# A change to a kernel

A Trainium2 kernel in raw Bass. Each change is traced through the code before it is run; then its result is given, and at the end why.

## The inputs

From the reference program:

~~~python
D_MODEL = 1024
BATCH = 1
SEQ = 256
DEPTH = 2
HEAD_DIM = 64
GDN_WIDTH = 3 * D_MODEL // 8
CONV_WIDTH = D_MODEL // 4
FOX_WIDTH = D_MODEL - GDN_WIDTH - CONV_WIDTH
MIX_WIDTH = GDN_WIDTH + CONV_WIDTH + FOX_WIDTH
GDN_HEADS = GDN_WIDTH // HEAD_DIM
FOX_HEADS = FOX_WIDTH // HEAD_DIM
GDN_SHORT_CONV = 4
GDN_CHUNK = 64
CONV_KERNEL = 31
FOX_BLOCK = 128
FFN_DENSE = ((8 * D_MODEL // 3 + 127) // 128) * 128
N_EXPERTS = 8
TOP_K = 2
FFN_EXPERT = 7 * D_MODEL // 2
MOE_BLOCK = 128
N_DENSE = (DEPTH + 1) // 2
N_MOE = DEPTH // 2
DEEPNORM_ALPHA = (2 * DEPTH) ** 0.25
DEEPNORM_BETA = (8 * DEPTH) ** -0.25
LN_EPS = 1e-5
NORM_EPS = 1e-6
IN_SIZES = (GDN_WIDTH, GDN_WIDTH, GDN_WIDTH, GDN_HEADS, GDN_HEADS, GDN_WIDTH,
            2 * CONV_WIDTH,
            FOX_WIDTH, FOX_WIDTH, FOX_WIDTH, FOX_HEADS)
IN_COLS = sum(IN_SIZES)
GRID_W = 64
CTX_LEN = 256
N_MIXERS = 4
Q_BLOCK = 128
ROPE_BASE = 10000.0
EPS = 1e-6
NEG_INF = -1e30
GQA_HEADS = 16
GQA_KV_HEADS = 4
def setup_inputs(seed=0):
    out = dict(first_inputs(seed))
    for name, value in second_inputs(seed + 1).items():
        if name != "x":
            out[name + "_2"] = value
    return out
def setup_inputs(seed=0):
    import zlib
    import numpy as np
    out = dict(_drawn_inputs(seed))
    spreads = {}
    factors = {'mix_scale': 3.266,
     'gdn_norm_w': 4.116,
     'cnv_dw_b': 5.077,
     'cnv_ln_g': 4.997,
     'cnv_ln_b': 8.0,
     'norm1_g_2': 8.0,
     'norm2_g_2': 6.481,
     'ffn_conv_b_2': 7.099,
     'gqa_q_norm_g_2': 8.0,
     'gqa_k_norm_g_2': 8.0,
     'mla_q_norm_g_2': 8.0,
     'mla_kv_norm_g_2': 8.0,
     'final_norm_g_2': 2.787}
    for name, (base, spread) in spreads.items():
        noise = np.random.default_rng([zlib.crc32(name.encode()), seed]).standard_normal(out[name].shape)
        drawn = base * np.exp(spread * noise) if base else spread * noise
        out[name] = jnp.asarray(drawn.astype(out[name].dtype))
    for name, factor in factors.items():
        out[name] = (out[name] * factor).astype(out[name].dtype)
    return out
~~~

## The kernel

This version passes the check below. Parts that the changes do not touch are left out, as marked.

~~~python
from contextlib import ExitStack
import numpy as np
import concourse.bass as bass
from concourse import mybir
P = 128
F32 = mybir.dt.float32
ALU = mybir.AluOpType
ACT = mybir.ActivationFunctionType
AX = mybir.AxisListType.X
D = 1024
T = 256
TT = T // P
KD = D // P
# ... lines 14 to 18 left out
KF = F1 // P
NE = 8
FE = 3584
KE = FE // P
# ... lines 23 to 26 left out
SLOT = 16
RING = 6
NBANK = 4
STAGES_A = [("in0", 25, 8), ("out0", 8, 8), ("up0", 2 * KF, 8), ("down0", 8, KF), ("in1", 25, 8), ("out1", 8, 8)]
# ... lines 31 to 37 left out
CK = 4
MOE_SLOTS = (2 * KE * KD + KD * KE) // SLOT
NDVE = 10
# ... lines 41 to 47 stand in the diff
    for array, group in (("a", STAGES_A), ("b", STAGES_B)):
        at = 0
        for name, n, k in group:
            size[name] = n, k
            source[name] = array, at
            at += -(-n * k // SLOT)
        source[array] = at
    tile, slot, src, free = {}, {}, [], []
    t = done = 0
    for name in ORDER:
# ... lines 58 to 74 stand in the diff
    ups = [(part, i) for part in range(NPART) for i in range(PK)]
    out = []
    for n, ph in enumerate(ups):
# ... lines 78 to 83 left out
CHUNKS = [(ph, st) for ph, n in enumerate(PH_CHUNKS) for st in range(n)]
# ... lines 85 to 95 left out
def columns(parts):
    at, out = 0, {}
# ... lines 98 to 116 left out
def build(nc, ws_a, ws_moe, ws_b, xT, ctxT, cT, pvec, prow, wsmall, wrouter, cst_d, out):
    with ExitStack() as ctx:
        sems = {}
        def sem(name):
            if name not in sems:
                sems[name] = ctx.enter_context(nc.semaphore(name))
            return sems[name]
        def sb(name, shape, dtype=F32):
            return ctx.enter_context(nc.sbuf_tensor(name, shape, dtype))
        ring = sb("ring", [P, RING * SLOT * P])
        X = sb("X_sb", [P, 2, KD, T])
        Y = sb("Y", [P, 2, KD, T])
        MIX = sb("MIX", [P, 2, KD, T])
# ... lines 130 to 136 left out
        mod = sb("mod", [P, 2, 48, 2])
        small = sb("small", [P, 640])
        P0 = ctx.enter_context(nc.psum_tensor("P0", [P, NBANK, 512], F32))
        P1 = ctx.enter_context(nc.psum_tensor("P1", [P, NBANK, 512], F32))
        P1f = P1[:, :, :].rearrange("p b c -> p (b c)")
        def arena_at(at, n):
            return arena[:, at:at + n]
        def c_(name, n=P):
            return cst[:, CST[name]:CST[name] + n]
        def v_(name, j=0, n=1):
            return pv[:, PV[name] + j:PV[name] + j + n]
# ... lines 148 to 150 left out
        x1, y1, mix1 = X[:, 1], Y[:, 1], MIX[:, 1]
# ... lines 152 to 180 left out
        def half(ap, h):
# ... lines 182 to 211 left out
        over = route[:, 64:120].rearrange("p (e k) -> p e k", e=NE)
        past = route[:, 120:240].rearrange("p (b e) -> p b e", b=NDYN)
        owner = route[:, 240:255]
        state = sb("state", [P, 3, P])
        csil = Mf[:, 1536:1792].rearrange("p (k c) -> p k c", c=32)
        ADR = arena_at(3584, 1024).rearrange("p (b c) -> p b c", b=2)
        rstd = sb("rstd", [P, 512])
        foxV = arena_at(11520, 768).rearrange("p (t c) -> p t c", t=TT)
        SC = arena_at(0, 1024).rearrange("p (b c) -> p b c", b=4)
        foxP = arena_at(1024, 1536).rearrange("p (b c) -> p b c", b=6)
# ... lines 222 to 263 left out
        SQH = arena_at(0, 4096).rearrange("p (k c) -> p k c", k=KD)
        ln_eps, rms_eps = stat[:, 20:21], stat[:, 21:22]
        neg_gain = {name: small[:, 544 + 8 * j:552 + 8 * j] for j, name in enumerate(("lmg0", "lfg0", "lmg1", "lfg1"))}
        YN = Mf[:, 0:2048].rearrange("p (k t) -> p k t", k=KD)
# ... lines 268 to 271 left out
            def take(self, name, n=1):
                self.taken[name] = self.taken.get(name, 0) + n
                self.eng.wait_ge(sem(name), self.taken[name])
# ... lines 275 to 279 left out
        def tile_ready(eng, i):
            eng.wait_ge(sem("tile_done"), i + 1)
        def evac(i, b):
            return sem(f"evacuated{b}")
        def tile_out(ins, i):
            ins.then_inc(sem(f"evacuated{i % NBANK}"), 1)
        def wait_out(eng, i):
            eng.wait_ge(sem(f"evacuated{i % NBANK}"), i // NBANK + 1)
# ... lines 288 to 308 left out
        def bc(ap, shape):
            return ap.to_broadcast(shape)
        block = ctx.enter_context(nc.Block())
        @block.sync
        def _(sp):
            def slot_dma(pos, src):
                return sp.dma_start(ring[:, pos * SLOT * P:(pos + 1) * SLOT * P], src)
            def stream(n):
                if n >= RING:
                    name, count = FREE[n - RING]
                    sp.wait_ge(sem(name), count)
                array, i = SOURCE[n]
                slot_dma(n % RING, (ws_a if array == "a" else ws_b)[i]).then_inc(sem(f"weights{n % RING}"), 16)
            sp.dma_start(X[:, 1], xT).then_inc(sem("x_in"), 16)
            sp.dma_start(cst[:, :], cst_d).then_inc(sem("consts_in"), 16)
            sp.dma_start(pv[:, :], pvec).then_inc(sem("params_in"), 16)
            sp.dma_start(pr[:, :, :], prow).then_inc(sem("rows_in"), 16)
            sp.dma_start(wsm[:, :, :, :], wsmall).then_inc(sem("small_in"), 16)
            sp.dma_start(wrt[:, :, :], wrouter).then_inc(sem("router_in"), 16)
            sp.dma_start(cvec[:, :, :], cT).then_inc(sem("c_in"), 16)
            for n in range(SLOT0["moe"]):
                stream(n)
            sp.wait_ge(sem("tile_done"), TILE["out1"] + 8)
            for c in range(NCH):
                ph, st = CHUNKS[c]
                part, i = PHASES[ph]
                if c == 1:
                    sp.wait_ge(sem("x_even"), 12)
                    sp.wait_ge(sem("x_odd"), 12)
                if c >= 2:
                    chunk_over(sp, c - 2)
                to = mring[c % 2].rearrange("p (e h c) -> p e h c", e=NE, h=2)
                for h in range(2):
                    if i < PK:
                        src = ws_up[up_index(ph), h, :, :, st * CK * P:(st + 1) * CK * P]
                    else:
                        t = (2 * (i - PK) + h) * KE + PK * part
                        src = ws_dn[2 * KE * KD // SLOT + t // SLOT, :, :, t % SLOT * P:(t % SLOT + CK) * P]
                    sp.dma_start(to[:, :, h], src).then_inc(sem(f"moe_w{c % 2}"), 16)
            for n in range(SLOT0["moe"], len(SOURCE)):
                i = n - SLOT0["moe"]
                if i < RING:
# ... lines 351 to 354 left out
                    slot_dma(n % RING, ws_b[SOURCE[n][1]]).then_inc(sem(f"weights{n % RING}"), 16)
                    if i == RING - 1:
                        sp.wait_ge(sem("combined"), KD)
                        sp.dma_start(X[:, 0], ctxT).then_inc(sem("ctx_in"), 16)
                else:
                    stream(n)
            for t in range(TT):
                sp.wait_ge(sem("out_ready"), t + 1)
                sp.dma_start(out[t * P:(t + 1) * P, :], Yf[:, t * D:(t + 1) * D]).then_inc(sem("stored"), 16)
            sp.wait_ge(sem("stored"), 16 * TT)
        @block.tensor
        def _(pe):
            C = Count(pe, "pe_own")
            def weights(n):
                pe.wait_ge(sem(f"weights{n % RING}"), 16 * (n // RING + 1))
            def blockap(n, j):
                at = (n % RING) * SLOT * P + j * P
                return ring[:, at:at + P]
            def linear_part(name, m, k, rhs, n, at, upto, ready=None):
                i = TILE[name] + m
                if at == 0 and i >= NBANK:
                    pe.wait_ge(sem(f"evacuated{i % NBANK}"), i // NBANK)
# ... lines 377 to 385 left out
                if upto == k:
                    ins.then_inc(sem("tile_done"), 1)
            def linear(name, tiles, k, rhs, n, first=0, ready=None):
                for m in range(first, first + tiles):
                    linear_part(name, m, k, rhs, n, 0, k, ready if m == first else None)
# ... lines 391 to 397 left out
            def x_wait(k):
# ... lines 399 to 403 left out
            def variance():
                for k in range(KD):
                    if k % 2 == 0:
# ... lines 407 to 413 stand in the diff
                        wait_out(pe, TILE[name] + m - 1)
# ... lines 415 to 421 stand in the diff
                if k == KD - 1:
                    ins.then_inc(sem("rms_sum"), 1)
            def linear_squared(name, k, rhs, n, ready=None):
                for m in range(KD):
                    linear(name, 1, k, rhs, n, first=m, ready=None if m else ready)
# ... lines 427 to 474 left out
            for l in range(2):
                for t in range(TT):
                    for k in range(KD):
                        if l and t == 0:
                            x_wait(k)
# ... lines 480 to 482 left out
                def tiles_in(a, b):
                    linear(f"in{l}", b - a, KD, lambda k: x1[:, k, :], T, first=a)
# ... lines 485 to 502 left out
                def chunks(lhs, rhs, i, h):
                    for r in range(6):
                        g = 2 * r + h
                        for c in (0, HD):
                            ins = nc.tensor.matmul(P1[c:c + HD, 2 * i + h, r * HD:(r + 1) * HD],
# ... lines 508 to 533 stand in the diff
                for h in range(2):
                    ins = nc.tensor.matmul(P1[:, h, 0:384], c_("blk"), half(YD, h), start=True, stop=True)
                ins.then_inc(sem("decay_sums"), 1)
                tiles_in(3, 5)
# ... lines 538 to 578 left out
                for b in range(NBANK):
                    wait_out(pe, TILE[f"in{l}"] + 24 - b)
                C.take("gram_read", 2)
                for j in range(6):
                    ins = nc.tensor.transpose(P1[:, 2 + j // 3, j % 3 * P:(j % 3 + 1) * P],
                                              foxvf[:, j % 3, j // 3 * P:(j // 3 + 1) * P], c_("ident"))
# ... lines 585 to 588 left out
                for lev in range(1, 6):
                    C.take("level_in")
                    for h in range(2):
# ... lines 592 to 598 stand in the diff
                        C.take("inv_y_read")
                        if lev < 5:
                            chunks(g3(XT), g3(YB), 1, h).then_inc(sem("inv_step"), 1)
                        chunks(g3(YB), g3(XT), 0, h).then_inc(sem("inv_step"), 1)
                    if lev == 5:
                        C.take("conv_out")
# ... lines 605 to 613 stand in the diff
                        C.take("ln_sq")
                    chunks(g3(XT), vb, 1, h).then_inc(sem("u_new"), 1)
# ... lines 616 to 627 left out
                for n in range(4):
# ... lines 629 to 635 left out
                    for hp in range(3):
                        ins = nc.tensor.matmul(P1[c:c + HD, 1, hp * P:(hp + 1) * P], FM[:, 3, hp * 2 + t, c:c + HD],
# ... lines 638 to 644 stand in the diff
                            hp, tg, par = g // 4, (g // 2) % 2, g % 2
                            if tg == t:
# ... lines 647 to 677 stand in the diff
                        for k in range(KD):
                            if t == 0:
                                x_wait(k)
                            ins = nc.tensor.matmul(P1[:, 0, 8 * t:8 * t + 8], x1[:, k, t * P:(t + 1) * P], wrt[:, k, :],
# ... lines 682 to 684 left out
                    for t in range(TT):
                        for k in range(KD):
# ... lines 687 to 692 stand in the diff
                    nc.tensor.matmul(P1[:, 1, 8:16], c_("ones"), picks[:, 0], start=False, stop=True)
                    nc.tensor.matmul(P1[:, 1, 16:24], c_("ones"), picks[:, 0], start=True, stop=False)
# ... lines 695 to 700 stand in the diff
                    for n, (k, at, w) in enumerate(GATHERS):
                        if n >= 8:
                            C.take(f"gathered{n % 2}")
                        for t in range(TT):
                            ins = nc.tensor.matmul(acc8(n % 8)[:, 0:w], XTM[:, t, k * P:(k + 1) * P], SEL[:, t, at:at + w],
# ... lines 706 to 718 left out
                    for c in range(NCH):
                        ph, st = CHUNKS[c]
                        part, i = PHASES[ph]
                        last = ends_phase(c)
# ... lines 723 to 741 left out
                        ins.then_inc(sem("rows_done" if last else "fixed_done"), 1)
# ... lines 743 to 782 left out
            for k in range(KD):
                x_wait(k)
            for k in range(KD):
                square_of(k, 2 * T)
            for l in range(2):
# ... lines 788 to 791 left out
                if l == 0:
# ... lines 793 to 796 left out
                    def head_rot(m):
                        C.take("head_normed")
                        src = Q2[:, 1, m] if m < 8 else K2[:, 1, m - 8]
# ... lines 800 to 810 left out
                    wait_out(pe, TILE["gin"] + 13)
                    wait_out(pe, TILE["gin"] + 12)
# ... lines 813 to 815 left out
                            ins = nc.tensor.transpose(P1f[:, i * P:(i + 1) * P], VF2[:, m, t * P:(t + 1) * P], c_("ident"))
# ... lines 817 to 827 left out
                else:
# ... lines 829 to 834 left out
                    wait_out(pe, TILE["min"] + 5)
                    nc.tensor.matmul(P1[:, 2, 0:T], c_("rot96"), KR[:, T:2 * T], start=True, stop=True)\
                        .then_inc(sem("krope_rot"), 1)
                    def q_rot(h):
                        wait_out(pe, TILE["uq"] + h)
# ... lines 840 to 843 left out
                    def v_flip(h):
                        wait_out(pe, TILE["ukv"] + h)
# ... lines 846 to 881 left out
        def _(act):
# ... lines 883 to 887 left out
            def attention(pairs, src, pb, ptb):
                n = len(pairs)
                for p in range(n + 2):
# ... lines 891 to 896 left out
                    if p >= 2:
                        w = pairs[p - 2][2] * P
                        for i in range(2):
# ... lines 900 to 902 left out
                            a.activation(ptb[:, (2 * (p - 2) + i) % 4, 0:w], P0[:, 2 + i, 0:w], ACT.Copy)\
                                .then_inc(sem("probsT"), 1)
                A.take("heads_out", 2)
            def root(ap):
                A.take("inverse_var")
# ... lines 908 to 914 stand in the diff
                                 ACT.Square).then_inc(sem("ln_sq"), 1)
# ... lines 916 to 921 stand in the diff
                        .then_inc(sem("x_even"), 1)
            def squares(name, segs):
                for k in range(KD):
                    if name:
                        wait_out(act, TILE[name] + k)
                    else:
                        A.take("x_odd" if k % 2 else "x_even")
                    src, dst = (X[:, :, k], SQH[:, k].rearrange("p (s t) -> p s t", s=2)) if segs == 2 else (x1[:, k], SQH[:, k, 0:T])
                    a.activation(dst, src, ACT.Square).then_inc(sem("sq"), 1)
# ... lines 931 to 939 left out
            for l in range(2):
# ... lines 941 to 976 left out
                if l == 0:
                    act.wait_ge(sem("c_in"), 16)
                    A.take("c_room")
                    a.activation(csil[:, :, 0:2], cvec[:, :, :], ACT.Silu).then_inc(sem("c_ready"), 1)
# ... lines 981 to 1018 left out
                for h in range(2):
                    A.take("inv_y")
                    a.activation(half(XI, h), P1h(0, h), ACT.Copy).then_inc(sem("inv_y_read"), 1)
                for m in range(17, 25):
# ... lines 1023 to 1039 stand in the diff
                for h in range(2):
                    A.take("u_new")
                    a.activation(U[:, h::2], P1h(1, h), ACT.Copy).then_inc(sem("u_ready"), 1)
                A.take("ln_var")
                a.activation(rstd[:, 0:T], P1[:, 3, 0:T], ACT.Sqrt, bias=ln_eps, scale=0.5 / P).then_inc(sem("ln_std"), 1)
                for n in range(4):
                    t, c = n // 2, (n % 2) * HD
                    A.take("qs")
# ... lines 1048 to 1056 stand in the diff
                for m in range(2):
                    ins = a.activation(mix1[:, 3 + m], upad[:, m, 0:T], ACT.Copy, scale=v_(f"mix{l}", 3 + m))
                A.link(ins, "conv_normed")
                warm(ACT.Sqrt)
                A.take("ss_sum")
# ... lines 1062 to 1068 stand in the diff
                        tile_ready(act, i)
                        if m >= 4:
                            wait_out(act, i - 7)
                        tile_out(a.activation(FS[:, m % 4, 0:T], bank(i, T), ACT.Silu), i)
                else:
                    A.take("top_diff")
                    a.activation(rt[:, 64:66], rt[:, 64:66], ACT.Exp).then_inc(sem("top_exp"), 1)
                    for t in range(TT):
                        A.take("x_flipped")
                        A.link(a.activation(XTM[:, t, :], P0[:, 2 * t:2 * t + 2, :].rearrange("p b c -> p (b c)"), ACT.Copy),
# ... lines 1079 to 1085 left out
                    at = act.alloc_register()
# ... lines 1087 to 1094 left out
                    for c in range(NCH):
# ... lines 1096 to 1100 left out
                        for kk in range(CK):
# ... lines 1102 to 1109 left out
                            for j, e in enumerate(mine):
                                act.reg_mov(at, act.to_reg(e))
                                e = act.snap(at, min_val=0, max_val=1024 * (NE - 1))
                                src = mring[c % 2][:, bass.ds(e, 1024)].rearrange("p (h k c) -> p h k c", h=2, k=CK)[:, :, kk]
                                ins = a.activation(CB[u % 3][:, NDVE + j].rearrange("p (h c) -> p h c", h=2), src, ACT.Copy)
# ... lines 1115 to 1117 left out
                    for j in range(3):
# ... lines 1119 to 1126 stand in the diff
            squares(None, 2)
            for l in range(2):
                shifts(2, 0)
                if l == 0:
                    for m in range(14):
                        i = TILE["gin"] + m
                        tile_ready(act, i)
                        if m < 12:
                            if m >= 2:
                                A.take("head_normed")
                            tile_out(a.activation(RAW[:, m % 2, :], bank(i), ACT.Copy), i)
# ... lines 1138 to 1150 left out
                    for m in range(2 * KF):
# ... lines 1152 to 1155 left out
                        a.activation(FS[:, m % 4, :], bank(i), ACT.Identity, bias=v_("fcb0", m),
                                     scale=v_("fcw0", 3 * m + 1)).then_inc(sem("centre"), 1)
# ... lines 1158 to 1161 left out
                else:
# ... lines 1163 to 1169 left out
                    for m in range(3):
                        wait_out(act, TILE["min"] + m)
# ... lines 1172 to 1177 left out
                    wait_out(act, TILE["min"] + 3)
                    wait_out(act, TILE["min"] + 4)
# ... lines 1180 to 1196 left out
                    for m in range(2 * KF):
# ... lines 1198 to 1201 left out
                        a.activation(FS[:, m % 4, 0:T], bank(i, T), ACT.Identity, bias=v_("fcb1", m),
                                     scale=v_("fcw1", 3 * m + 1)).then_inc(sem("centre"), 1)
# ... lines 1204 to 1213 left out
        def _(dve):
# ... lines 1215 to 1225 left out
            def wide_norm(y, g, b):
                V.take("ln_mean")
                mean = bc(P1[:, 0, 0:T].unsqueeze(1), [P, 2, T])
# ... lines 1229 to 1233 left out
                for j in range(KD // 2):
                    L(v.tensor_tensor(y[:, 2 * j:2 * j + 2], y[:, 2 * j:2 * j + 2],
                                      bc(rstd[:, 0:T].unsqueeze(1), [P, 2, T]), ALU.mult), "ln_scaled")
# ... lines 1237 to 1242 stand in the diff
                return bc(ap.unsqueeze(1), [P, n, HD])
            def attention(pairs, prep, pb, put):
# ... lines 1245 to 1275 left out
            for l in range(2):
# ... lines 1277 to 1314 left out
                def taps(first, last):
                    for j in range(first, last):
# ... lines 1317 to 1321 left out
                def tok_norm(k):
                    V.take("tok_read")
                    tk = tok[:, 768 * k:768 * k + 768]
                    sqv = LT
# ... lines 1326 to 1331 stand in the diff
                L(v.tensor_copy(gcs, P1[:, 3, 0:48]))
                L(v.tensor_tensor(el, gcs[:, 12:24], gcs[:, 0:12], ALU.subtract), "decay_tok")
                for h in range(2):
                    L(v.tensor_tensor(half(decT, h), P1h(0, h), gb(gcs[:, h:12:2], HD), ALU.subtract),
# ... lines 1336 to 1369 left out
                for h in range(2):
                    V.take("gram")
                    L(v.tensor_tensor(half(LT, h), P1h(0, h), half(decS, h), ALU.mult))
                    L(v.scalar_tensor_tensor(half(XT, h), half(LT, h), -1.0, mb(clevel(0), 6), ALU.mult, ALU.mult))
                    L(v.tensor_tensor(half(XT, h), half(XT, h), mb(cident, 6), ALU.add), "start_in")
# ... lines 1375 to 1379 left out
                for h in range(2):
# ... lines 1381 to 1394 stand in the diff
                            V.take("inv_step")
                            L(v.tensor_tensor(half(XI, h), half(XI, h), P1h(1, h), ALU.subtract))
                        V.take("inv_step")
                        L(v.tensor_tensor(half(XT, h), half(XT, h), P1h(0, h), ALU.subtract), "inv_zt_read")
                    if lev < 4:
# ... lines 1400 to 1406 stand in the diff
                for m in range(13, 16):
                    wait_out(dve, base + m)
                for m in range(3):
                    L(v.tensor_scalar(gateS[:, m * T:(m + 1) * T], gateS[:, m * T:(m + 1) * T], v_(f"mix{l}", m), None,
# ... lines 1411 to 1415 left out
                for n in range(4):
                    t, c = n // 2, (n % 2) * HD
                    if n == 1:
# ... lines 1419 to 1426 stand in the diff
                                      ALU.subtract), "v_new")
                    V.take("qs")
                    if n < 3:
                        for par in range(2):
                            r = par * HD
                            sd = state[r:r + HD, :, r:r + HD]
                            L(v.tensor_tensor(sd, sd, bc(EG[r:r + HD, n % 2, :, t].unsqueeze(2), [HD, 3, HD]), ALU.mult))
# ... lines 1434 to 1444 left out
                L(v.tensor_reduce(ss[:, 0:12], U, AX, ALU.add), "ss_sum")
# ... lines 1446 to 1452 stand in the diff
                                             P1[:, h, 0:384], v_(f"gnorm{l}"), gateS[:, 384 * h:384 * h + 384],
# ... lines 1454 to 1459 left out
                attention(FOX_PAIRS, prep, foxP,
                          lambda hp, t, src: v.tensor_scalar(mix1[:, 5 + hp, t * P:(t + 1) * P], src, v_(f"mix{l}", 5 + hp),
                                                             None, ALU.mult))
                V.take("conv_normed")
                for m in range(KD):
                    i = TILE[f"out{l}"] + m
                    tile_ready(dve, i)
                    tile_out(v.scalar_tensor_tensor(y1[:, m], x1[:, m], ALPHA, bank(i, T), ALU.mult, ALU.add), i)
                for m in range(KD - NBANK, KD):
# ... lines 1469 to 1474 stand in the diff
                        wait_out(dve, i)
                        tile_out(v.tensor_tensor(HID[:, m * T:(m + 1) * T], FS[:, m % 4, 0:T], bank(i + 1, T), ALU.mult), i + 1)
                    for m in range(KD):
                        i = TILE["down0"] + m
                        tile_ready(dve, i)
                        tile_out(v.scalar_tensor_tensor(y1[:, m], x1[:, m], ALPHA, bank(i, T), ALU.mult, ALU.add), i)
                    for m in range(KD - NBANK, KD):
                        wait_out(dve, TILE["down0"] + m)
                else:
# ... lines 1484 to 1493 left out
                    for j in range(2):
                        L(v.tensor_reduce(mx[j], lg, AX, ALU.max))
                        L(v.tensor_tensor(tmp, lg, bc(mx[j].unsqueeze(2), [P, TT, NE]), ALU.is_equal))
                        L(v.tensor_tensor(tmp, tmp, rank, ALU.mult))
                        L(v.tensor_reduce(rt[:, 52:54], tmp, AX, ALU.max))
                        L(v.tensor_tensor(oh[j], tmp, bc(rt[:, 52:54].unsqueeze(2), [P, TT, NE]), ALU.is_equal))
                        if j == 0:
                            L(v.tensor_scalar(tmp, oh[0], -3.0e38, None, ALU.mult))
# ... lines 1502 to 1507 stand in the diff
                    L(v.tensor_tensor(gate[:, 1], gate[:, 0], rt[:, 64:66], ALU.mult))
# ... lines 1509 to 1516 left out
                    L(v.tensor_tensor(over, bc(cnt.unsqueeze(2), [P, NE, 7]), bc(e32[:, 1:8].unsqueeze(1), [P, NE, 7]),
# ... lines 1518 to 1543 left out
                    at = dve.alloc_register()
# ... lines 1545 to 1558 left out
                    for c in range(NCH):
# ... lines 1560 to 1564 left out
                        for kk in range(CK):
# ... lines 1566 to 1571 left out
                            for j, e in enumerate(mine):
                                dve.reg_mov(at, dve.to_reg(e))
                                e = dve.snap(at, min_val=0, max_val=1024 * (NE - 1))
                                src = mring[c % 2][:, bass.ds(e, 1024)].rearrange("p (h k c) -> p h k c", h=2, k=CK)[:, :, kk]
# ... lines 1576 to 1730 left out
def constants():
    i = np.arange(P)
    a, b = i[:, None], i[None, :]
    same = a // HD == b // HD
# ... lines 1735 to 1744 left out
    for dim, name, heads, at in ((64, "64", 2, 0), (32, "96", 1, 64)):
        half, q = dim // 2, dim // 4
# ... lines 1747 to 1762 left out
def kernel(**inputs):
# ... lines 1764 to 1778 left out
    up = np.stack([w1, w3], axis=1).transpose(0, 4, 3, 1, 2, 5).reshape(NE, KE, P, SLOT * P)
# ... lines 1780 to 1790 left out
    ada = [tiles(z["ada_w_2"][l], [m * P for m in range(48)], KD) for l in range(2)]
# ... lines 1792 to 1802 left out
    def taps(w, order=None):
# ... lines 1804 to 1836 left out
~~~

## The check

Each version is built for the chip and then run in the instruction-level simulator with its race detector on. The run must end, and the outputs must be finite and agree with the reference within bounds. A version can fail by a data race, a semaphore race, a deadlock, NaN or inf, wrong values, a read of memory that it has not written, or a refusal by the build. The simulator fills memory that was never written with NaN and refuses most reads of bytes that still belong to an earlier tile.

## Change 1, to the kernel above

~~~diff
--- before.py
+++ after.py
@@ -41,7 +41,7 @@
 STAGES_B = [("ada0", 24, SLOT), ("gin", 14, 8), ("gout", 8, 8), ("fup0", 2 * KF, 8), ("fdown0", 8, KF),
             ("ada1", 24, SLOT), ("min", 6, 8), ("uq", 16, 3), ("ukv", 16, 2), ("mout", 8, 8),
             ("fup1", 2 * KF, 8), ("fdown1", 8, KF)]
-ORDER = ["in0", "ada0", "out0", "up0", "down0", "in1", "ada1", "out1", "moe",
+ORDER = ["in0", "ada0:0:6", "out0", "ada0:6:7", "up0", "down0", "ada0:7:8", "in1", "ada1:0:6", "out1", "ada1:6:8", "moe",
          "gin", "gout", "fup0", "fdown0", "min", "uq", "ukv", "mout", "fup1", "fdown1"]
 def plan():
     size, source = {}, {}
@@ -58,17 +58,22 @@
         slot[name] = len(src)
         if name == "moe":
             continue
+        if ":" in name:
+            name, first, last = name.split(":")
+            array, at = source[name]
+            for g in range(int(first), int(last)):
+                slot[name, g] = len(src)
+                done += 1
+                src += [(array, at + 3 * g + j) for j in range(3)]
+                free += [("ada_done", done)] * 3
+            continue
         n, k = size[name]
         array, at = source[name]
         slots = -(-n * k // SLOT)
         src += [(array, at + j) for j in range(slots)]
-        if name.startswith("ada"):
-            free += [("ada_done", done + j // 3 + 1) for j in range(slots)]
-            done += slots // 3
-        else:
-            tile[name] = t
-            free += [("tile_done", t + min(n * k - 1, SLOT * j + SLOT - 1) // k + 1) for j in range(slots)]
-            t += n
+        tile[name] = t
+        free += [("tile_done", t + min(n * k - 1, SLOT * j + SLOT - 1) // k + 1) for j in range(slots)]
+        t += n
     return tile, slot, src, free, source["a"], source["b"]
 TILE, SLOT0, SOURCE, FREE, N_A, N_B = plan()
 def moe_phases():
@@ -407,7 +412,26 @@
                         C.take("ln_sq")
                     ins = nc.tensor.matmul(P1[:, 1, 0:T], c_("ones"), SQN[:, k * T:(k + 1) * T], start=k == 0, stop=k == KD - 1)
                 ins.then_inc(sem("ln_var"), 1)
-            def linear_normed(name, k, rhs, ready=None):
+            def ada(g, at, upto, b, half):
+                s = SLOT0[f"ada{l}", g]
+                if at == 0:
+                    for j in range(3):
+                        weights(s + j)
+                for k in range(at, upto):
+                    for j in range(3):
+                        pos = (s + j) % RING * SLOT * P
+                        w = ring[:, pos:pos + SLOT * P].rearrange("p (m k c) -> p m k c", m=2, k=KD)[:, :, k]
+                        ins = nc.tensor.matmul(P0[32 * j:32 * j + 32, b, 256 * half:256 * half + 256],
+                                               csil[:, k, :], w, start=k == 0, stop=k == KD - 1)
+                if upto == KD:
+                    ins.then_inc(sem("ada_done"), 1)
+            def ada_flip(to, n, n_adr):
+                C.take("ada_rows")
+                for q in range(2 * n):
+                    ins = nc.tensor.transpose(to[:, 96 * q:96 * q + 96], ADR[0:96, n_adr, q * P:(q + 1) * P],
+                                              c_("ident")[0:96, 0:96])
+                ins.then_inc(sem("ada_flipped"), 1)
+            def linear_normed(name, k, rhs, ready=None, groups=()):
                 for m in range(KD):
                     linear(name, 1, k, rhs, T, first=m, ready=None if m else ready)
                     if m:
@@ -415,7 +439,12 @@
                         mean_of(y1, m - 1)
                 wait_out(pe, TILE[name] + KD - 1)
                 mean_of(y1, KD - 1)
+                b = (TILE[name] + KD - 2) % NBANK
+                if groups:
+                    ada(groups[0], 0, 3, b, 0)
                 variance()
+                for n, g in enumerate(groups):
+                    ada(g, 0 if n else 3, KD, b, n)
             def square_of(k, n):
                 C.take("sq")
                 ins = nc.tensor.matmul(P1[:, 0, 0:n], c_("ones"), SQH[:, k, 0:n], start=k == 0, stop=k == KD - 1)
@@ -508,26 +537,13 @@
                                                    lhs[c:c + HD, g], cident[c:c + HD] if rhs is None else rhs[c:c + HD, g],
                                                    start=True, stop=True)
                     return ins
-                def ada(g, at, upto):
-                    s = SLOT0[f"ada{l}"] + 3 * g
-                    if at == 0:
-                        for j in range(3):
-                            weights(s + j)
-                    for k in range(at, upto):
-                        for j in range(3):
-                            pos = (s + j) % RING * SLOT * P
-                            w = ring[:, pos:pos + SLOT * P].rearrange("p (m k c) -> p m k c", m=2, k=KD)[:, :, k]
-                            ins = nc.tensor.matmul(P0[32 * j:32 * j + 32, g // 2, 256 * (g % 2):256 * (g % 2) + 256],
-                                                   csil[:, k, :], w, start=k == 0, stop=k == KD - 1)
-                    if upto == KD:
-                        ins.then_inc(sem("ada_done"), 1)
-                def ada_flip(b):
-                    C.take("ada_rows")
-                    for q in range(4):
-                        ins = nc.tensor.transpose(P0[:, b, 96 * q:96 * q + 96], ADR[0:96, b % 2, q * P:(q + 1) * P],
-                                                  c_("ident")[0:96, 0:96])
-                    ins.then_inc(sem("ada_flipped"), 1)
-                tiles_in(0, 3)
+                tiles_in(0, 1)
+                if l:
+                    ada_flip(P0[:, (TILE["in1"] + 2) % NBANK], 1, 0)
+                tiles_in(1, 2)
+                if l:
+                    C.take("mod_ready")
+                tiles_in(2, 3)
                 C.take("decay_in")
                 for j, mname in enumerate(("triT", "blk", "half0", "half1")):
                     nc.tensor.matmul(P1[:, 3, j * G:(j + 1) * G], c_(mname), gst, start=True, stop=True)
@@ -592,7 +608,8 @@
                         if lev > 1:
                             C.take("inv_zt_read")
                         chunks(g3(MT[lev % 2]), g3(XI), 0, h).then_inc(sem("inv_y"), 1)
-                    ada(lev - 1, 0, 3)
+                    if lev % 2:
+                        ada(lev // 2, 0, 3, lev // 4, lev // 2 % 2)
                     if lev == 1:
                         C.take("v_ready")
                     for h in range(2):
@@ -605,9 +622,10 @@
                         for m in range(2):
                             ins = nc.tensor.matmul(P1[:, 3, 0:T], c_("ones"), cacc[:, m, :], start=m == 0, stop=m == 1)
                         ins.then_inc(sem("ln_mean"), 1)
-                    ada(lev - 1, 3, KD)
-                    if lev in (3, 5):
-                        ada_flip(lev // 2 - 1)
+                    if lev % 2:
+                        ada(lev // 2, 3, KD, lev // 4, lev // 2 % 2)
+                    if lev == 4:
+                        ada_flip(P0[:, 0], 2, 0)
                 for h in range(2):
                     C.take("inv_zt_read")
                     if h:
@@ -638,7 +656,7 @@
                                                state[:, hp, :], start=True, stop=True)
                     ins.then_inc(sem("qs"), 1)
                     if n < 3:
-                        ada(5 + n, 0, 3)
+                        ada(3 + n, 0, 3, (3 + n) // 2, (3 + n) % 2)
                     C.take("v_new")
                     if n < 3:
                         for g in range(G):
@@ -647,31 +665,35 @@
                                 ins = nc.tensor.matmul(P1[par * HD:(par + 1) * HD, 2, hp * HD:(hp + 1) * HD],
                                                        kg[c:c + HD, g], vn[c:c + HD, g], start=True, stop=True)
                         ins.then_inc(sem("state_add"), 1)
-                        ada(5 + n, 3, KD)
+                        ada(3 + n, 3, KD, (3 + n) // 2, (3 + n) % 2)
                         if n == 1:
-                            ada_flip(2)
+                            ada_flip(P0[:, 1], 2, 1)
                         C.take("state_ready")
                 C.take("qs_read")
                 for h in range(2):
                     ins = chunks(g3(AT), vn, 0, h)
                 ins.then_inc(sem("intra"), 1)
-                ada_flip(3)
+                ada_flip(P0[:, 2], 2, 0)
                 C.take("delta_out")
                 for r in range(6):
                     ins = nc.tensor.transpose(P1[:, r // 3, r % 3 * P:(r % 3 + 1) * P],
                                               O1[:, 2 * r:2 * r + 2, :].rearrange("p g d -> p (g d)"), c_("ident"))
                 ins.then_inc(sem("delta_flipped"), 1)
                 C.take("delta_read")
-                C.take("mod_ready", 2 * NBANK)
+                C.take("mod_ready", 6)
                 attention(FOX_PAIRS,
                           lambda h, t, nk: (foxq[h % 2 * HD:h % 2 * HD + HD, h // 2, t * P:(t + 1) * P],
                                             foxk[h % 2 * HD:h % 2 * HD + HD, h // 2, 0:nk * P]),
                           lambda h, j: foxV[:, j, h * HD:(h + 1) * HD], foxP, foxPT)
-                linear_normed(f"out{l}", KD, lambda k: mix1[:, k, :])
+                linear_normed(f"out{l}", KD, lambda k: mix1[:, k, :], groups=(6, 7) if l else (6,))
                 if l == 0:
-                    linear("up0", 2 * KF, KD, lambda k: x1[:, k, :], T, ready=x_wait)
+                    linear("up0", 1, KD, lambda k: x1[:, k, :], T, ready=x_wait)
+                    ada_flip(P0[:, (TILE["up0"] + 2) % NBANK], 1, 0)
+                    linear("up0", 1, KD, lambda k: x1[:, k, :], T, first=1)
+                    C.take("mod_ready")
+                    linear("up0", 2 * KF - 2, KD, lambda k: x1[:, k, :], T, first=2)
                     linear_normed("down0", KF, lambda k: HID[:, k * T:(k + 1) * T],
-                                  ready=lambda k: wait_out(pe, TILE["up0"] + 2 * k + 1))
+                                  ready=lambda k: wait_out(pe, TILE["up0"] + 2 * k + 1), groups=(7,))
                 else:
                     pe.wait_ge(sem("router_in"), 16)
                     for t in range(TT):
@@ -687,6 +709,7 @@
                             ins = nc.tensor.transpose(P0[:, 2 * t + k // 4, (k % 4) * P:(k % 4 + 1) * P],
                                                       x1[:, k, t * P:(t + 1) * P], c_("ident"))
                         ins.then_inc(sem("x_flipped"), 1)
+                    ada_flip(P1[:, 3], 2, 0)
                     C.take("picked")
                     nc.tensor.matmul(P1[:, 1, 0:8], c_("tri"), picks[:, 0], start=True, stop=True)
                     nc.tensor.matmul(P1[:, 1, 8:16], c_("tri"), picks[:, 1], start=True, stop=False)
@@ -695,6 +718,7 @@
                     nc.tensor.matmul(P1[:, 1, 16:24], c_("ones"), picks[:, 1], start=False, stop=True)\
                         .then_inc(sem("ranks"), 1)
                     C.take("x_rows", 2)
+                    C.take("mod_ready", 2)
                     C.take("row_map")
                     C.take("ranks_read")
                     C.take("ramp_read")
@@ -908,7 +932,12 @@
                 A.link(a.activation(ap, ap, ACT.Sqrt), "inverse_std")
             def warm(function):
                 A.link(a.activation(stat[:, 24:25], c_("ones", 1), function))
-            def layer_norm(y, g, b):
+            def ada_rows(done, flipped, b, n, n_adr):
+                act.wait_ge(sem("ada_done"), done)
+                if flipped:
+                    act.wait_ge(sem("ada_flipped"), flipped)
+                a.activation(ADR[0:96, n_adr, 0:256 * n], P0[0:96, b, 0:256 * n], ACT.Copy).then_inc(sem("ada_rows"), 1)
+            def layer_norm(y, g, b, rows=None):
                 for j in range(KD // 2):
                     A.take("ln_xc")
                     a.activation(SQN[:, 2 * j * T:2 * (j + 1) * T], y[:, 2 * j:2 * j + 2].rearrange("p k t -> p (k t)"),
@@ -916,6 +945,8 @@
                 warm(ACT.Sqrt)
                 A.take("ln_var")
                 a.activation(rstd[:, 0:T], P1[:, 1, 0:T], ACT.Sqrt, bias=ln_eps, scale=1.0 / D).then_inc(sem("ln_std"), 1)
+                if rows:
+                    ada_rows(*rows)
                 for k in range(0, KD, 2):
                     A.take("ln_scaled")
                     a.activation(x1[:, k], y[:, k], ACT.Identity, bias=v_(b, k), scale=neg_gain[g][:, k:k + 1])\
@@ -1023,17 +1054,12 @@
                     side_in(m)
                 A.take("v_flipped")
                 a.activation(foxV, P1v[:, 1], ACT.Copy).then_inc(sem("v_ready"), 1)
-                def ada_rows(b):
-                    act.wait_ge(sem("ada_done"), 8 * l + 2 * b + 2)
-                    if b >= 2:
-                        act.wait_ge(sem("ada_flipped"), NBANK * l + b - 1)
-                    a.activation(ADR[0:96, b % 2], P0[0:96, b, :], ACT.Copy).then_inc(sem("ada_rows"), 1)
                 for lev in range(1, 6):
                     for h in range(2):
                         A.take("inv_y")
                         a.activation(half(YB, h), P1h(0, h), ACT.Copy).then_inc(sem("inv_y_read"), 1)
-                    if lev in (2, 4):
-                        ada_rows(lev // 2 - 1)
+                    if lev == 4:
+                        ada_rows(8 * l + 2, 5 * l, 0, 2, 0)
                 A.take("ln_xc")
                 a.activation(csq, cacc, ACT.Square).then_inc(sem("ln_sq"), 1)
                 warm(ACT.Sqrt)
@@ -1048,9 +1074,9 @@
                     dst = O1[c:c + HD].rearrange("p (h b) d -> p h (b d)", h=3)[:, :, t * P:(t + 1) * P]
                     A.link(a.activation(dst, P1[c:c + HD, 1, 0:384].rearrange("p (h d) -> p h d", h=3), ACT.Copy), "qs_read")
                     if n == 0:
-                        ada_rows(2)
+                        ada_rows(8 * l + 4, 5 * l, 1, 2, 1)
                     if n == 2:
-                        ada_rows(3)
+                        ada_rows(8 * l + 6, 5 * l + 1, 2, 2, 0)
                 A.take("ln_scaled")
                 for m in range(2):
                     A.link(a.activation(upad[:, m, 0:T], cacc[:, m], ACT.Silu, bias=v_(f"clb{l}", m), scale=v_(f"clg{l}", m)))
@@ -1062,7 +1088,8 @@
                 a.activation(ss[:, 0:12], ss[:, 0:12], ACT.Sqrt, bias=rms_eps, scale=1.0 / HD).then_inc(sem("ss_std"), 1)
                 warm(ACT.Exp)
                 attention(FOX_PAIRS, lambda u, w: SC[:, u % 4, 0:w], foxP, foxPT)
-                layer_norm(y1, f"lmg{l}", f"lmb{l}")
+                layer_norm(y1, f"lmg{l}", f"lmb{l}",
+                           (8 * l + 7 + l, 5 * l + 3, (TILE[f"out{l}"] + KD - 2) % NBANK, 1 + l, 0))
                 if l == 0:
                     for m in range(KF):
                         i = TILE["up0"] + 2 * m
@@ -1119,8 +1146,10 @@
                         act.wait_ge(sem("hidden_flipped"), 2 * PK * NPART + j + 1)
                         a.activation(SELT[:, 2 * j:2 * j + 2].rearrange("p g t -> p (g t)"), P1[:, 2 + j % 2, :], ACT.Copy)\
                             .then_inc(sem("hidden_stored"), 1)
-                yl = YN if l else y1
-                layer_norm(yl, f"lfg{l}", f"lfb{l}")
+                if l:
+                    layer_norm(YN, "lfg1", "lfb1")
+                else:
+                    layer_norm(y1, "lfg0", "lfb0", (8, 4, (TILE["down0"] + KD - 2) % NBANK, 1, 0))
             act.wait_ge(sem("ctx_in"), 16)
             A.take("x_odd", 12)
             A.take("x_even", 12)
@@ -1237,6 +1266,14 @@
                     k = 2 * j + 1
                     L(v.tensor_scalar(x1[:, k], y[:, k], neg_gain[g][:, k:k + 1], v_(b, k), ALU.mult, ALU.add), "x_odd")
                 V.take("x_even", KD // 2)
+            def modulation(turned, layer, first, n):
+                V.take("ada_flipped")
+                for g in range(n):
+                    m = 6 * (first + g)
+                    L(v.tensor_tensor(mod[:, layer, m:m + 6, :].rearrange("p (j h) c -> p h j c", h=2),
+                                      turned[:, 192 * g:192 * g + 192].rearrange("p (h j r) -> p h j r", h=2, j=3)[:, :, :, 0:2],
+                                      bc(v_(f"adab{layer}", m, 6).rearrange("p (j h) -> p h j", h=2).unsqueeze(3), [P, 2, 3, 2]),
+                                      ALU.add), "mod_ready")
             def gb(ap, c):
                 return bc(ap.unsqueeze(2), [P, ap.shape[1], c])
             def mb(ap, n=G):
@@ -1326,6 +1363,8 @@
                     L(v.tensor_tensor(sqv, tk, tk, ALU.mult))
                     L(v.tensor_reduce(ss[:, 12 * k:12 * k + 12], g3(sqv), AX, ALU.add), "ss_sum" if k else None)
                 tokg = tok.rearrange("p (g d) -> p g d", d=HD)
+                if l:
+                    modulation(P0[:, (TILE["in1"] + 2) % NBANK], 0, 7, 1)
                 conv4(0)
                 conv4(1)
                 V.take("decay_sums")
@@ -1381,14 +1420,6 @@
                     V.take("gram")
                     L(v.tensor_tensor(half(AT, h), P1h(1, h), half(decT, h), ALU.mult), "gram_read")
                 taps(11, 17)
-                def modulation(b):
-                    V.take("ada_flipped")
-                    for g in range(2):
-                        m = 12 * b + 6 * g
-                        L(v.tensor_tensor(mod[:, l, m:m + 6, :].rearrange("p (j h) c -> p h j c", h=2),
-                                          P0[:, b, 192 * g:192 * g + 192].rearrange("p (h j r) -> p h j r", h=2, j=3)[:, :, :, 0:2],
-                                          bc(v_(f"adab{l}", m, 6).rearrange("p (j h) -> p h j", h=2).unsqueeze(3), [P, 2, 3, 2]),
-                                          ALU.add), "mod_ready")
                 for lev in range(1, 6):
                     for h in range(2):
                         if lev < 5:
@@ -1400,7 +1431,7 @@
                         L(v.tensor_tensor(g3(MT[lev % 2]), g3(LT), mb(clevel(lev + 2)), ALU.mult), "level_in")
                     if lev < 5:
                         taps(14 + 3 * lev, 17 + 3 * lev if lev < 4 else CONVK)
-                modulation(0)
+                modulation(P0[:, 0], l, 0, 2)
                 V.take("ln_mean")
                 L(v.tensor_scalar(rstd[:, 0:T], P1[:, 3, 0:T], 0.5 / P, None, ALU.mult))
                 L(v.tensor_tensor(cacc, cacc, bc(rstd[:, 0:T].unsqueeze(1), [P, 2, T]), ALU.subtract), "ln_xc")
@@ -1419,8 +1450,8 @@
                         V.take("ln_std")
                         L(v.reciprocal(rstd[:, 0:T], rstd[:, 0:T]))
                         L(v.tensor_tensor(cacc, cacc, bc(rstd[:, 0:T].unsqueeze(1), [P, 2, T]), ALU.mult), "ln_scaled")
-                    if n in (1, 2):
-                        modulation(n)
+                    if n == 2:
+                        modulation(P0[:, 1], l, 2, 2)
                     V.take("ws")
                     pick = [z[c:c + HD].rearrange("p (h b) d -> p h (b d)", h=3)[:, :, t * P:(t + 1) * P] for z in (vn, U)]
                     L(v.tensor_tensor(pick[0], pick[1], P1[c:c + HD, 0, 0:384].rearrange("p (h d) -> p h d", h=3),
@@ -1446,7 +1477,7 @@
                 V.take("ss_std")
                 L(v.reciprocal(ss[:, 0:12], ss[:, 0:12]))
                 L(v.tensor_tensor(O1, O1, gb(ss[:, 0:12], HD), ALU.mult), "delta_out")
-                modulation(3)
+                modulation(P0[:, 2], l, 4, 2)
                 V.take("delta_flipped")
                 for h in range(2):
                     L(v.scalar_tensor_tensor(mix1[:, 0:3].rearrange("p m t -> p (m t)")[:, 384 * h:384 * h + 384],
@@ -1469,6 +1500,7 @@
                     wait_out(dve, TILE[f"out{l}"] + m)
                 wide_norm(y1, f"lmg{l}", f"lmb{l}")
                 if l == 0:
+                    modulation(P0[:, (TILE["up0"] + 2) % NBANK], 0, 6, 1)
                     for m in range(KF):
                         i = TILE["up0"] + 2 * m
                         tile_ready(dve, i + 1)
@@ -1502,6 +1534,7 @@
                             L(v.tensor_tensor(lg, lg, tmp, ALU.add))
                     L(v.tensor_tensor(picks, oh[0], oh[1], ALU.add), "picked")
                     L(v.tensor_tensor(rt[:, 64:66], mx[1], mx[0], ALU.subtract), "top_diff")
+                    modulation(P1[:, 3], 1, 6, 2)
                     V.take("top_exp")
                     L(v.tensor_scalar(rt[:, 66:68], rt[:, 64:66], 1.0, None, ALU.add))
                     L(v.reciprocal(gate[:, 0], rt[:, 66:68]))
~~~

### Trace

1. Hunks in order.
- `ORDER` and `plan()`: ada groups 6 and 7 move later in the weight stream. New keys `slot[name, g]`, and `free` entries on `ada_done`.
- `ada`, `ada_flip`: hoisted, with bank and half as arguments. `linear_normed` gains `groups`, which write P0 bank `b`.
- in-stage: a flip into a P0 bank at l=1 and a `mod_ready` take. Levels 1, 3, 5 and n=0..2 carry groups 0..5. Flips go to P0 banks 0, 1, 2.
- out, up0, down0: groups 6 and 7, and a flip in up0. MoE: a flip into `P1[:, 3]` and `mod_ready` 2.
- ACT: `ada_rows` with explicit counts, also inside `layer_norm`.
- DVE: `modulation` takes the turned bank, layer, first group and count, and is called at new places.
- The sync block is not in the diff.

2. Stream positions. Slots are in0 13 (0..12), ada0:0:6 18 (13..30), out0 4 (31..34), ada0:6:7 3 (35..37), up0 22 (38..59), down0 11 (60..70), ada0:7:8 3 (71..73), in1 13 (74..86), ada1:0:6 18 (87..104), out1 4 (105..108), ada1:6:8 6 (109..114). `SLOT0["moe"]` is 115. The old order gives 13+24+4+22+11+13+24+4 = 115 as well, so post-MoE ring positions are unchanged. `done` runs 1..8 and 9..16, the order in which PE finishes the groups.

3. Does `ada` find `l`? It is defined before `for l in range(2)` but called inside it, and `f"ada{l}"` is read at the call. Groups 0..5 get banks 0,0,1,1,2,2 and halves 0,1,0,1,0,1: level 5 gives `lev // 4` = 1 and `lev // 2 % 2` = 0. Closed.

4. PSUM bits. `start=k == 0` on half 1 clears a bank's bits in its quadrant, and the Trainium skill (PSUM page) says this clears bits, not data. Half 0 is complete before half 1 starts, and each j has its own quadrant. In out1, `ada(7, 0, KD, b, 1)` comes after `ada(6, 3, KD, b, 0)`. No sum is interrupted.

5. Flip counts. Flips per layer 0: level 4, n=1, after `intra`, up0, then one in in1; that is 5. Layer 1 adds 6, 7, 8 and the MoE flip 9. `ada_rows` waits for `5*l`, `5*l`, `5*l+1`, `5*l+3`, and for 4 in down0. The last earlier reader of ADR half 0 is flip 1 for groups 4,5, flip 3 for group 6, flip 4 for group 7 and flip 5 at layer 1's level 4. All agree. `done` waits are 2, 4, 6, 7, 8, then 10, 12, 14, 16 (`8*l+7+l` at l=1). These agree too.

6. `mod_ready`: 6 in layer 0, 1 in up0, 1 in in1, 6 in layer 1, 2 in MoE. PE takes 6, 1, 1, 6, 2. DVE's `ada_flipped` takes follow the flip order. Counts close at 16 and 9.

7. Banks of the late groups. TILE: out0 25, up0 33, down0 77, in1 85, out1 110. For out0, b = 31 % 4 = 3, and m=7 waits tile 31 out. The up0 flip goes to 35 % 4 = 3, and tile 35 follows the `mod_ready` take. For down0, b = 83 % 4 = 3 and the in1 flip goes to 87 % 4 = 3, again before tile 87. For out1, b = 116 % 4 = 0. DVE may still be reading tile 117 in bank 1, a different bank.

8. Can these wait on each other? ACT stops in `layer_norm` at `ada_done`, which PE signals after `variance()` without needing `ln_scaled`. PE's up0 flip needs `ada_rows`, which ACT issues before x. DVE modulates before its up0 loop, and PE has only to deliver tile 33 first. No cycle there. At in1, DVE's earlier lines are partly left out; the printed ones before `conv4(0)` need no tile beyond the first two.

9. Now the ring at the end of layer 1. Slots 109..114 take positions 1,2,3,4,5,0: the whole ring holds ada groups 6 and 7. Position 0 (n=114) waits `FREE[108]`, out1's last tile, `tile_done` 118. Then SP runs `sp.wait_ge(sem("tile_done"), TILE["out1"] + 8)`, which is the same 118, already met, and issues chunk 0 into `mring[0]`. Nothing on SP waits for `ada_done` 16.

10. When does PE read those slots? `ada(groups[0], 0, 3, b, 0)` stands after the last `wait_out` and `mean_of`, hence after `tile_done` 118, and group 7 after `variance()`. Before the change out1's weights were the last in the ring, so 118 meant that the ring was finished with. Now it does not.

11. Is `mring[0]` in the ring? Its definition is left out. `to` is `p (e h c)` with 8*2*512 = 8192 fp32, so two buffers take 16384 columns. The ring is 12288, X, Y and MIX 4096 each, and the arena is at least 12288; that is 36864 columns, and with 16384 it is 53248, exactly the roughly 208 KiB the skill's SBUF page leaves, before `cst`, `mod`, `small` and `state`. So the chunk buffers must share older space. The wait guarding chunk 0 is the last ring reader of the old code. After MoE the first `RING` slots also avoid `stream`'s `FREE` wait and have their own lines 351 to 354, as they would if MoE had taken over the ring. The printed lines point to `mring[0]` on the ring, though `CB` there is conceivable.

12. Consequence if so: with 8192 of 12288 columns covered, at least two whole ring positions that hold ada weights are overwritten by chunk 0. PE's group 6 or 7 matmuls are not ordered before that DMA. The weight DMA itself is not ordered before it either: SP issues both in turn, and the skill's DMA page says that two DMAs on one queue are not ordered in their writes. If `mring[0]` lay instead over the arena's low part, `ADR` at 3584 would be in its way until flip 9.

13. Remaining places. The MoE flip writes `P1[:, 3]`; the gathers come after `C.take("mod_ready", 2)`. Any earlier user of that bank in lines 682 to 700 is partly unseen. `csil` lies in `Mf`, as does `YN`, but `YN` is written long after group 7.

14. Weighing: counts, banks and flips hold. The fault met first would be the unaltered `TILE["out1"] + 8` wait, which no longer covers the ring's last readers. The expected result is a data race between chunk 0's DMA and the ada weights; the doubt is the omitted definition of `mring`.

Verdict before the run: it fails with a data race (chance of passing: 24 in 100).

### Result

The version failed with a data race.

~~~text
RaceCondition: Single-core race (core 0)
WRITE(ring) without proper synchronization with prior op WRITE(ring) that updates weights0 to 320, but this WRITE only waited on weights0 >= 304. Both are SDMA packets (numbered per (queue, engine) ring, over the whole run, in the order their producers registered them): prior is packets on HWDGE queue of SP (qSPDynamicHW) engines 0,1,2,3,4,5,6,7,8,9,10,11,12,13,14,15 (#121 on engine 0); current is packets on HWDGE queue of SP (qSPDynamicHW) engines 0,1,2,3,4,5,6,7,8,9,10,11,12,13,14,15 (#122 on engine 0): same ring (engine 0), but no packet from #121 up to (not including) #122 carries DMB or W [cut]
Prior Instruction I-282 :  SP DMACopy wait:S[tile_done]>=118 out=[dt.float32@ring_set:[[12288, 128], [1, 2048]]] in=[dt.float32@ws_b_set+23855104:[[2048, 128], [1, 2048]]] queue=qSPDynamicHW mode=Copy oob_is_err=True cce_op=AluOpType.bypass single_packet=False ant_dge_precooked=True  update:S[weights0]+=16
Current Instruction I-284 :  SP DMACopy wait:S[tile_done]>=118 out=[dt.float32@ring_set:[[12288, 128], [1024, 8], [1, 512]]] in=[dt.float32@ws_moe_set:[[2048, 128], [11010048, 8], [1, 512]]] queue=qSPDynamicHW mode=Copy oob_is_err=True cce_op=AluOpType.bypass single_packet=False ant_dge_precooked=True  update:S[moe_w0]+=16
~~~

## Trying a fix

Steps 9 to 12 already found it: I-282 loads slot 114 into ring position 0, and I-284, chunk 0, overwrites it behind `tile_done` 118 alone. SP needs `ada_done` 16. Step 12's `ADR` concern likely applies to chunk 1, if its left-out buffer overlaps the arena, so that chunk waits for flip 9.

~~~diff
--- before.py
+++ after.py
@@ -335,4 +335,5 @@
                 stream(n)
             sp.wait_ge(sem("tile_done"), TILE["out1"] + 8)
+            sp.wait_ge(sem("ada_done"), 16)
             for c in range(NCH):
                 ph, st = CHUNKS[c]
@@ -341,4 +342,5 @@
                     sp.wait_ge(sem("x_even"), 12)
                     sp.wait_ge(sem("x_odd"), 12)
+                    sp.wait_ge(sem("ada_flipped"), 9)
                 if c >= 2:
                     chunk_over(sp, c - 2)
~~~

`ada_done` 16 follows PE's waits for all six last slots and its reads of them, so chunk 0 comes after both. Sixteen and nine are the final counts, and neither needs a chunk, so no deadlock or uncounted increment is expected. The remaining risk is a left-out MoE buffer, such as `XTM` or `SEL`, over `ADR` or `csil`, or an unseen user of `P1[:, 3]`. Passing is somewhat more likely than not. Chance of passing: 64 in 100.

The patched version passed the check.

The pass confirms that the patched order is accepted; the patched version was not run on a chip. The `ada_done` wait cures the fault and gives up chunk 0's overlap with groups 6 and 7. The `ada_flipped` wait is a guess at a left-out buffer. No run tested it alone, the message does not call for it, and it may add more order than needed by holding chunk 1 until flip 9.

## Why change 1 failed

The rule that decides the case is in the Trainium skill's DMA page: a shared queue does not order two DMAs' writes. In the first kernel slot 114 held out1's last weights, so a count of 118 proved that it had landed and been read.

A chip could be harmed. Writes may land in either order, and nothing keeps chunk 0 from replacing slots 109, 110, 111 and 114 before PE reads them, so modulation or expert weights could be corrupted (not run).

The trace in hindsight. The forecast before the first run was right. Steps 9 and 10 decided it, and step 12 foresaw the reported pair of DMAs.

Step 7 is false in "DVE may still be reading tile 117 in bank 1": `wait_out(pe, TILE[name] + KD - 1)` waits for tile 110 + 7 = 117 before `ada(groups[0], 0, 3, b, 0)`.

Step 11 rested on a left-out definition; its sum, 53248 columns or 208 KiB, recounts. The message settles it: `mring[0]` starts at ring column 0. With 8192 columns, chunk 0 covers positions 0 to 3. Step 12's alternative, `mring[0]` over the arena and `ADR`, falls away. Where `mring[1]` lies is not printed, so the pass of the patched version does not show that its second wait was needed.

To carry over. When new readers of a streamed ring are moved behind the stage that used to be last, check every wait that hands the ring's memory to another buffer: it must be ordered after the new last reader's reads, whether it counts them or something that follows them.
